# A change to a kernel

A Trainium2 kernel in Tile. Each change is traced through the code before it is run; then its result is given, and at the end why.

## The inputs

From the reference program:

~~~python
D_MODEL = 1024
BATCH = 1
SEQ = 512
DEPTH = 2
HEAD_DIM = 64
ROPE_THETA = 500000.0
ROT_DIMS = HEAD_DIM // 4
NORM_EPS = 1e-6
D_FF = 2816
Q_BLOCK = 128
MASK_BIG = 1e30
NSA_HEADS = 8
NSA_KV_GROUPS = 2
NSA_HPG = NSA_HEADS // NSA_KV_GROUPS
CMP_LEN = 32
CMP_STRIDE = 16
CMP_HIDDEN = 2 * HEAD_DIM
SEL_LEN = 64
SEL_TOPN = 16
SEL_LOCAL = 2
WIN_LEN = 512
DIL_HEADS = 8
DIL_PAIRS = ((128, 1), (512, 4), (2048, 16))
MLA_HEADS = 16
MLA_Q_RANK = 256
MLA_KV_RANK = 128
MLA_NOPE = 64
MLA_ROPE = 32
MLA_V = 64
NSA_Q_W = NSA_HEADS * HEAD_DIM
NSA_KV_W = NSA_KV_GROUPS * HEAD_DIM
NSA_GATE_W = 3 * NSA_HEADS
DIL_W = DIL_HEADS * HEAD_DIM
EVEN_IN_SPLITS = (NSA_Q_W,) + (NSA_KV_W,) * 6 + (NSA_GATE_W,) + (DIL_W,) * 3
EVEN_IN_W = sum(EVEN_IN_SPLITS)
EVEN_OUT_W = NSA_Q_W + DIL_W
MLA_IN_W = MLA_Q_RANK + MLA_KV_RANK + MLA_ROPE
N_EVEN = (DEPTH + 1) // 2
N_ODD = DEPTH // 2
CTX_LEN = 256
GRID_W = 64
N_MIXERS = 3
MIXER_POOL = 0
MIXER_ATTN = 1
MIXER_RET = 2
ATTN_HEADS = 8
def setup_inputs(seed=0):
    out = dict(first_inputs(seed))
    for name, value in second_inputs(seed + 1).items():
        if name != "x":
            out[name + "_2"] = value
    return out
def setup_inputs(seed=0):
    import zlib
    import numpy as np
    out = dict(_drawn_inputs(seed))
    spreads = {}
    factors = {'ffn1_norm': 4.299,
     'ffn2_norm': 4.75,
     'mix_norm': 6.912,
     'nsa_cmp_pos_k': 8.0,
     'nsa_cmp_pos_v': 2.686,
     'mla_q_norm': 8.0,
     'mla_kv_norm': 8.0,
     'final_norm': 2.759,
     'ctx_2': 5.181,
     'ada_b_2': 3.743,
     'pool_b_2': 8.0,
     'pool_scale_2': 3.966,
     'attn_q_gain_2': 8.0,
     'attn_k_gain_2': 8.0,
     'ffn_conv_b_2': 32.722}
    for name, (base, spread) in spreads.items():
        noise = np.random.default_rng([zlib.crc32(name.encode()), seed]).standard_normal(out[name].shape)
        drawn = base * np.exp(spread * noise) if base else spread * noise
        out[name] = jnp.asarray(drawn.astype(out[name].dtype))
    for name, factor in factors.items():
        out[name] = (out[name] * factor).astype(out[name].dtype)
    return out
~~~

## The kernel

This version passes the check below. Parts that the changes do not touch are left out, as marked.

~~~python
import math
from contextlib import ExitStack, contextmanager
import numpy as np
import concourse.bacc as bacc
import concourse.bass as bass
import concourse.tile as tile
from concourse import mybir
from concourse.bass_utils import run_bass_kernel_spmd
F32 = mybir.dt.float32
F32R = mybir.dt.float32r
BF = mybir.dt.bfloat16
I32 = mybir.dt.int32
AF = mybir.ActivationFunctionType
OP = mybir.AluOpType
AX = mybir.AxisListType
PSUM = bass.MemoryType.PSUM
D, S, C, FF = 1024, 512, 256, 2816
KD = D // 128
KF = FF // 128
NB = S // 128
EPS = 1e-6
NEG = -1e30
PARTS = ((0, 8), (8, 16), (16, 22))
EV_GROUPS = (
# ... lines 25 to 31 left out
EV_W = tuple(sum(n for _, n in g) for g in EV_GROUPS)
def _rope_np(theta, pos, dims):
    inv = (np.float32(theta) ** (-np.arange(0, dims, 2, dtype=np.float32) / np.float32(dims))).astype(np.float32)
    ang = pos.astype(np.float32)[:, None] * inv[None, :]
    return np.cos(ang).astype(np.float32), np.sin(ang).astype(np.float32)
def _by_block(t):
    return np.ascontiguousarray(t.reshape(NB, 128, -1).transpose(1, 0, 2))
# ... lines 39 to 58 left out
    cc, sc = _rope_np(10000.0, t % 64, 64)
# ... lines 60 to 78 left out
def _cols(v):
    return np.asarray(v).reshape(-1, 128).T
COLS = {}
def _pack_cols(a):
    parts, at = [], 0
    for name, v in a:
        m = _cols(v)
        COLS[name] = (at, m.shape[1])
        at += m.shape[1]
        parts.append(m)
    return np.ascontiguousarray(np.concatenate(parts, 1))
def _ktiles(w):
    return w.reshape(w.shape[0] // 128, 128, w.shape[1])
def _up(wa, wb):
    k, n = wa.shape
    a = wa.reshape(KD, 128, n // 128, 128).transpose(2, 1, 0, 3)
    b = wb.reshape(KD, 128, n // 128, 128).transpose(2, 1, 0, 3)
    return np.ascontiguousarray(np.stack([a, b], 2)).reshape(n // 128, 128, 2048)
def _pairs(w, k0, k1):
    n = w.shape[1]
    t = w[k0 * 128:k1 * 128].reshape(k1 - k0, 128, n // 256, 2, 128).transpose(2, 1, 3, 0, 4)
    return np.ascontiguousarray(t).reshape(n // 256, 128, 2 * (k1 - k0) * 128)
def _down(w):
    out = np.zeros((12, 128, 2048), w.dtype)
    for i, (k0, k1) in enumerate(PARTS):
        out[4 * i:4 * i + 4, :, :2 * (k1 - k0) * 128] = _pairs(w, k0, k1)
    return out
def _rows(w, cuts):
    out = []
    for at, n in cuts:
        t = _ktiles(w)[:, :, at:at + n]
        out.append(t)
    t = np.concatenate(out, 2)
    k, _, n = t.shape
    h = k // 2
    return np.ascontiguousarray(t.reshape(2, h, 128, n).transpose(0, 2, 1, 3)).reshape(2, 128, h * n)
def pack(i):
# ... lines 116 to 121 left out
    for l in range(2):
        for b in (1, 2):
            up.append(_up(i[f"ffn{b}_w_gate"][l], i[f"ffn{b}_w_up"][l]))
            dn.append(_down(i[f"ffn{b}_w_down"][l]))
    for l in range(2):
        w = i["ffn_w_up_2"][l]
        up.append(_up(w[:, :FF], w[:, FF:]))
        dn.append(_down(i["ffn_w_down_2"][l]))
    o["up"] = np.stack(up)
    o["down"] = np.stack(dn)
# ... lines 132 to 155 left out
    aw = i["ada_w_2"].reshape(2, KD, 128, 24, 256).transpose(0, 3, 2, 1, 4)
    o["adaw"] = np.ascontiguousarray(aw).reshape(2, 24, 128, 2048)
    pk, pv = (i[f"nsa_cmp_pos_{n}"][0].reshape(16, 2, 64).transpose(1, 2, 0).reshape(128, 16) for n in "kv")
    cols = [("f1", i["ffn1_norm"]), ("f2", i["ffn2_norm"]), ("mix", i["mix_norm"]), ("fin", i["final_norm"]),
            ("nw", i["norm_w_2"]), ("pb", i["pool_b_2"]), ("psc", i["pool_scale_2"]), ("ab", i["ada_b_2"]),
            ("mq", i["mla_q_norm"]), ("mkv", i["mla_kv_norm"]),
# ... lines 162 to 166 left out
class Net:
    def __init__(self, tc, aps, ctx):
        self.tc, self.nc, self.a, self.ctx = tc, tc.nc, aps, ctx
        nc = self.nc
        self.cst = ctx.enter_context(tc.tile_pool(name="cst", bufs=1))
        self.wp = ctx.enter_context(tc.tile_pool(name="wp", bufs=1))
        self.act = ctx.enter_context(tc.tile_pool(name="act", bufs=1))
        self.extra, self.later, self.ticks, self.every = [], [], 0, 2
        self.x = []
        for k in range(KD):
            t = self.cst.tile([128, S], F32, name=f"x{k}")
            nc.sync.dma_start(t, aps["xT"][:, k])
            self.x.append(t)
        self.cols = self.cst.tile([128, aps["cols"].shape[1]], F32, name="cols")
        nc.scalar.dma_start(self.cols, aps["cols"])
        self.ident = self.cst.tile([128, 128], F32, name="ident")
        nc.scalar.dma_start(self.ident, aps["ident"])
        self.identr = self.cst.tile([128, 128], F32R, name="identr")
        nc.vector.tensor_copy(self.identr, self.ident)
        self.identb = self.cst.tile([128, 128], BF, name="identb")
        nc.vector.tensor_copy(self.identb, self.ident)
        causal = self.act.tile([128, 128], F32, name="causal", tag="dg", bufs=2)
        nc.scalar.dma_start(causal, aps["causal"])
        self.maskb = self.cst.tile([128, 128], BF, name="maskb")
        nc.vector.tensor_copy(self.maskb, causal)
        self.ones = self.cst.tile([128, 128], F32, name="ones")
        nc.vector.memset(self.ones, 1.0)
        self.mean = self.cst.tile([128, 1], F32, name="mean")
        nc.vector.memset(self.mean, 1.0 / D)
    def col(self, name, i, n=1):
        at, w = COLS[name]
        assert i + n <= w
        return self.cols[:, at + i:at + i + n]
    @contextmanager
    def phase(self, name, **banks):
        with self.psum(name, **banks):
            with self.sbuf(name) as tp:
                yield tp
    @contextmanager
    def psum(self, name, **banks):
        with self.tc.tile_pool(name=name + "_ps", bufs=1, space=PSUM, reuse_waits="tile") as ps:
            self.ps, self.banks = ps, banks
            yield ps
    @contextmanager
    def sbuf(self, name):
        with self.tc.tile_pool(name=name + "_sb", bufs=1, reuse_waits="tile") as tp:
            self.tp = tp
            yield tp
    def bank(self, tag, name=None, dt=F32, n=512):
        return self.ps.tile([128, n], dt, name=name or tag, tag=tag, bufs=self.banks[tag])
    def tmp(self, tag, bufs, n=512, dt=F32, shape=None, name=None):
        return self.tp.tile(shape or [128, n], dt, name=name or tag, tag=tag, bufs=bufs)
    def raw(self, src, n=2048):
        t = self.wp.tile([128, 2048], F32, name="raw", tag="raw", bufs=2)
        self.nc.sync.dma_start(t[:, :n], src)
        return t
    def unit(self, src, n=2048, chunk=1024):
        nc = self.nc
        raw = self.raw(src, n)
        out = []
        for at in range(0, n, chunk):
            m = min(chunk, n - at)
            h = self.wp.tile([128, 1024], F32R, name="whi", tag="whi", bufs=3)
            l = self.wp.tile([128, 1024], F32R, name="wlo", tag="wlo", bufs=3)
            nc.scalar.copy(h[:, :m], raw[:, at:at + m])
            nc.vector.tensor_tensor(l[:, :m], raw[:, at:at + m], h[:, :m], op=OP.subtract)
            out.append((h, l))
        return out, chunk
    @staticmethod
    def blk(u, at, n=128):
        u, chunk = u
        h, l = u[at // chunk]
        at %= chunk
        assert at + n <= chunk
        return h[:, at:at + n], l[:, at:at + n]
    def mm3(self, ps, w, x, start, stop):
        mm = self.nc.tensor.matmul
        mm(ps, w[0], x[0], start=start, stop=False)
        mm(ps, w[0], x[1], start=False, stop=False)
        mm(ps, w[1], x[0], start=False, stop=stop)
    def split(self, h, l, src, scale=None):
        nc = self.nc
        if scale is None:
            nc.scalar.copy(h, src)
            nc.vector.tensor_tensor(l, src, h, op=OP.subtract)
        else:
            nc.scalar.activation(h, src, AF.Copy, scale=scale)
            nc.vector.scalar_tensor_tensor(l, src, scale, h, op0=OP.mult, op1=OP.subtract)
    def rsqrt(self, y, v, tmp):
        nc = self.nc
        nc.vector.tensor_scalar(tmp.bitcast(I32), v.bitcast(I32), 1, None, op0=OP.logical_shift_right)
        nc.vector.tensor_scalar(y.bitcast(I32), tmp.bitcast(I32), -1.0, float(0x5F3759DF), op0=OP.mult, op1=OP.add)
        for _ in range(3):
            nc.vector.tensor_tensor(tmp, y, y, op=OP.mult)
            nc.vector.scalar_tensor_tensor(tmp, tmp, -0.5, v, op0=OP.mult, op1=OP.mult)
            nc.vector.scalar_tensor_tensor(y, tmp, 1.5, y, op0=OP.add, op1=OP.mult)
    def pair(self, k):
        h = self.act.tile([128, S], F32R, name="xh", tag=f"xh{k}")
        l = self.act.tile([128, S], F32R, name="xl", tag=f"xl{k}")
        return h, l
    def squares(self, ss, k, src, scale=1.0):
        nc = self.nc
        if k == 0:
            nc.scalar.activation(ss, src, AF.Square, scale=scale)
        else:
            q = self.act.tile([128, S], F32, name="sq", tag="sq", bufs=2)
            n = src.shape[1]
            nc.scalar.activation(q[:, :n], src, AF.Square, scale=scale)
            nc.vector.tensor_tensor(ss, ss, q[:, :n], op=OP.add)
    def newss(self, n=S):
        t = self.act.tile([128, S], F32, name="ss", tag="ss", bufs=2)
        return t[:, :n]
    def scaled(self, g):
        xs, ss = [None] * KD, []
        def split(k):
            xs[k] = self.pair(k)
            self.split(*xs[k], self.x[k], g(k))
        def sq(k):
            if not ss:
                ss.append(self.newss())
            self.squares(ss[0], k, self.x[k])
        return (xs, ss), split, sq
    def meansq(self, ss, tag="ps", rows=D):
        nc = self.nc
        n = ss.shape[1] // 128
        ps = self.bank(tag, "pr")
        for b in range(n):
            nc.tensor.matmul(ps[:, b:b + 1], ss[:, b * 128:b * 128 + 128], self.mean, start=True, stop=True)
        v = self.act.tile([128, 16], F32, name="rv", tag="rv", bufs=4)
        return ps[:, 0:n], v, n
    def rnorm(self, ss, tag="ps"):
        nc = self.nc
        ps, v, n = self.meansq(ss, tag)
        nc.vector.tensor_scalar(v[:, 0:n], ps, EPS, None, op0=OP.add)
        self.rsqrt(v[:, 4:4 + n], v[:, 0:n], v[:, 8:8 + n])
        return v[:, 4:4 + n]
    def roots(self, ss, ss2):
        nc = self.nc
        r1 = self.rnorm(ss)
        ps, v, n = self.meansq(ss2)
        nc.vector.tensor_tensor(v[:, 0:n], ps, r1, op=OP.mult)
        nc.vector.tensor_tensor(v[:, 0:n], v[:, 0:n], r1, op=OP.mult)
        nc.vector.tensor_scalar(v[:, 0:n], v[:, 0:n], EPS, None, op0=OP.add)
        self.rsqrt(v[:, 4:4 + n], v[:, 0:n], v[:, 8:8 + n])
        nc.vector.tensor_tensor(v[:, 12:12 + n], v[:, 4:4 + n], r1, op=OP.mult)
        return r1, v[:, 12:12 + n]
    def spread(self, r, tag="ps", name="R"):
        nc = self.nc
        n = r.shape[1]
        ps = self.bank(tag, "pR")
        for b in range(n):
            dg = self.act.tile([128, 128], F32, name="dg", tag="dg", bufs=2)
            nc.vector.tensor_scalar(dg, self.ident, r[:, b:b + 1], None, op0=OP.mult)
            nc.tensor.matmul(ps[:, b * 128:b * 128 + 128], self.ones, dg, start=True, stop=True)
        R = self.tmp(name, 1)
        nc.scalar.copy(R[:, :n * 128], ps[:, :n * 128])
        return R[:, :n * 128]
    def swiglu(self, f, op, after):
        nc = self.nc
        xs, ss = op
        with self.phase(f"ffn{f}", ps=8):
            R = None
            wait = []
            def evac(j, pg, pu):
                gt = self.tmp("gt", 3)
                nc.vector.tensor_tensor(gt, pg, R, op=OP.mult)
                nc.scalar.activation(gt, gt, AF.Silu)
                ut = self.tmp("ut", 3)
                nc.vector.tensor_tensor(ut, pu, R, op=OP.mult)
                nc.vector.tensor_tensor(ut, ut, gt, op=OP.mult)
                h = self.tmp("ah", 10, dt=F32R)
                l = self.tmp("al", 10, dt=F32R)
                self.split(h, l, ut)
                al.append((h, l))
            for i, (k0, k1) in enumerate(PARTS):
                al = []
                for j in range(k0, k1):
# ... lines 344 to 346 left out
                        self.mm3(pg, self.blk(u, k * 128), xs[k], k == 0, k == KD - 1)
                    for k in range(KD):
                        self.mm3(pu, self.blk(u, 1024 + k * 128), xs[k], k == 0, k == KD - 1)
                    if j == 0:
                        r = self.rnorm(ss[0])
                        wait = [(j, pg, pu)]
                        continue
                    if j == 1:
                        R = self.spread(r)
                        evac(*wait[0])
                    evac(j, pg, pu)
                    self.tick()
                n = k1 - k0
                for m2 in range(4):
                    u = self.unit(self.a["down"][f, 4 * i + m2, :, :2 * n * 128], 2 * n * 128)
                    for mm in range(2):
                        m = 2 * m2 + mm
                        ps = self.bank("ps", "pd")
                        for k in range(n):
                            self.mm3(ps, self.blk(u, (mm * n + k) * 128), al[k], k == 0, k == n - 1)
                        nc.vector.scalar_tensor_tensor(self.x[m], ps, 0.5, self.x[m], op0=OP.mult, op1=OP.add)
                        if i == 2:
                            for fn in after:
                                fn(m)
                    self.tick()
            self.flush()
            self.totals()
    def tick(self):
        self.ticks += 1
        if self.ticks % self.every == 0:
            self.flush()
            if self.extra:
                self.later = [fn() for fn in self.extra.pop(0)]
    def flush(self):
        for fn in self.later:
            if fn is not None:
                fn()
        self.later = []
    def residual(self, src, moving, after, late, gate=None):
        nc = self.nc
        for m2 in range(4):
            u = self.unit(src[m2])
            for mm in range(2):
                m = 2 * m2 + mm
                ps = self.bank("s", "pd")
                for k in range(KD):
                    self.mm3(ps, self.blk(u, (mm * KD + k) * 128), moving[k], k == 0, k == KD - 1)
                g = 1.0 if gate is None else gate(m)
                nc.vector.scalar_tensor_tensor(self.x[m], ps, g, self.x[m], op0=OP.mult, op1=OP.add)
                for fn in after:
                    fn(m)
        for fn in late:
            for m in range(KD):
                fn(m)
    def rope(self, view, half, tab):
        nc = self.nc
        h = view.shape[1]
        w = 2 * half
        t = self.tmp("ropet", 2, shape=[128, h, w], name="rt")
        u = self.tmp("ropeu", 2, shape=[128, h, w], name="ru")
        def tb(a, b):
            return tab[:, None, a:b].to_broadcast([128, h, b - a])
        nc.vector.tensor_tensor(t, view, tb(0, w), op=OP.mult)
        nc.vector.tensor_tensor(u[:, :, 0:half], view[:, :, half:w], tb(w, w + half), op=OP.mult)
        nc.vector.tensor_tensor(u[:, :, half:w], view[:, :, 0:half], tb(w + half, 2 * w), op=OP.mult)
        nc.vector.tensor_tensor(view, t, u, op=OP.add)
    def project(self, units, n, xs, evac, nb=NB, tag="s"):
        ps = {}
# ... lines 415 to 427 left out
    def units_attention(self, units, scale, skew=3):
        nc = self.nc
        n = len(units)
        def scores(u):
            i, nk = u["i"], 128 * (u["i"] + 1)
            s = self.bank("s", "sc")
            u["qk"](s, i, max(256, nk))
            sm = self.tmp("sm", 8, 4)
            p = self.tmp("P", 4)
            nc.vector.reduce_max(sm[:, 0:1], s[:, :nk], axis=AX.X)
            nc.vector.tensor_scalar(sm[:, 1:2], sm[:, 0:1], -scale, None, op0=OP.mult)
            nc.scalar.activation(p[:, :nk], s[:, :nk], AF.Exp, bias=sm[:, 1:2], scale=scale, accum_out=sm[:, 2:3])
# ... lines 440 to 445 left out
        def turn(u):
            i, nk = u["i"], 128 * (u["i"] + 1)
            t = self.bank("t", "pt")
            for j in range(i + 1):
                nc.tensor.transpose(t[:, j * 128:j * 128 + 128], u["p"][:, j * 128:j * 128 + 128], self.ident)
            pt = self.tmp("PT", 6)
            nc.scalar.copy(pt[:, :nk], t[:, :nk])
            u["pt"] = pt
        def values(ua, ub):
            i = ua["i"]
            if i == 0 and ua["first"]:
                self.obank = self.bank("o", "po")
            for j in range(i + 1):
                for u, lo in ((ua, 0), (ub, 64)):
                    nc.tensor.matmul(self.obank[lo:lo + 64, i * 128:i * 128 + 128], u["v"](j),
                                     u["pt"][:, j * 128:j * 128 + 128],
                                     start=(i == 0 and j == 0 and u["first"]),
                                     stop=(i == NB - 1 and j == i and u["last"]))
            if ub["done"] is not None and i == NB - 1:
                ub["done"](self.obank)
# ... lines 466 to 475 left out
    def store(self, p):
        def done(bank):
            self.o[p] = self.pair(p)
            self.split(*self.o[p], bank)
        return done
    def dup_transpose(self, src, n, dst, b):
        nc = self.nc
        for c0 in range(0, n, 4):
            t = self.bank("t", "tr", F32R)
            m = min(4, n - c0)
            for c in range(m):
                nc.tensor.transpose(t[:, c * 128:c * 128 + 128], src(c0 + c).rearrange("p a d -> p (a d)"), self.identr)
            tv = t.rearrange("p (c t) -> p c t", c=4)[:, :m]
            for d, c in dst(c0, m):
                nc.scalar.copy(d[:, :, b * 128:b * 128 + 128], tv[:, c:c + d.shape[1]])
    def even(self, op, after, late):
# ... lines 492 to 494 left out
        SC = 0.125
        self.o = [None] * KD
        with self.phase("ev", s=4, t=2, o=2) as keep:
            rp = keep.tile([128, NB, 32], F32, name="rp")
            nc.scalar.dma_start(rp, a["ropep"])
            cneg = keep.tile([128, NB, 32], F32, name="cneg")
            nc.scalar.dma_start(cneg, a["cmpneg"])
            cone = keep.tile([128, NB, 32], F32, name="cone")
            nc.scalar.dma_start(cone, a["cmpone"])
            gates = keep.tile([128, NB, 24], F32, name="gates")
            VN = [keep.tile([128, 256], F32, name=f"vn{b}") for b in range(NB)]
            tq, tk, tv = [[keep.tile([128, 512], F32, name=f"t{n}{b}") for b in range(NB)] for n in "qkv"]
            kcT = keep.tile([128, 2, 32], F32, name="kcT")
            VB = keep.tile([128, 2, 2, 128], F32, name="VB")
            nc.vector.memset(VB, 0.0)
            QT = [keep.tile([128, 2, S], F32R, name="QT", tag="QT", bufs=4) for _ in range(4)]
            KT = [keep.tile([128, 2, 2, S], F32R, name="KT", tag="KT", bufs=2) for _ in range(2)]
# ... lines 512 to 514 left out
                def scale_into(dst, ps, b, n=512):
                    nc.scalar.activation(dst, ps[:, :n], AF.Copy, scale=r[:, b:b + 1])
                def ev0(b, ps):
                    nonlocal r
                    if r is None:
                        r = self.rnorm(ss[0], "t")
                    g0[b] = self.tmp("g0", 4)
                    scale_into(g0[b], ps, b)
                    v = g0[b][:, 0:384].rearrange("p (h d) -> p h d", d=64)
                    self.rope(v[:, :, 0:16], 8, rp[:, b])
                def ev1(b, ps):
                    g1[b] = self.tmp("g1", 4)
                    scale_into(g1[b], ps, b)
                    v = g1[b].rearrange("p (h d) -> p h d", d=64)
                    self.rope(v[:, :, 0:16], 8, rp[:, b])
                def ev2(b, ps):
                    scale_into(VN[b], ps, b, 256)
                    nc.scalar.activation(gates[:, b], ps[:, 256:280], AF.Copy, scale=r[:, b:b + 1])
                def ev3(b, ps):
                    scale_into(tq[b], ps, b)
                    self.rope(tq[b].rearrange("p (h d) -> p h d", d=64)[:, :, 0:16], 8, rp[:, b])
                def ev4(b, ps):
                    scale_into(tk[b], ps, b)
                    self.rope(tk[b].rearrange("p (h d) -> p h d", d=64)[:, :, 0:16], 8, rp[:, b])
                def ev5(b, ps):
                    scale_into(tv[b], ps, b)
                def units(g):
                    n = EV_W[g]
                    return [a["evin"][2 * g + i, :, :4 * n] for i in range(2)]
# ... lines 544 to 571 left out
                def post1():
                    for b in range(NB):
                        for g in range(2):
                            qs = self.tmp("qs", 2, shape=[128, 4, 2, 64], dt=F32R)
                            v = g1[b][:, 256 * g:256 * g + 256].rearrange("p (h d) -> p h d", d=64)
                            self.split(qs[:, :, 0], qs[:, :, 1], v)
                            self.dup_transpose(lambda c: qs[:, c], 4,
                                               lambda c0, m, g=g: [(QT[2 * g], 0), (QT[2 * g + 1], 2)], b)
# ... lines 580 to 624 left out
            with self.sbuf("ev_b") as tp:
                dl = self.act.tile([128, 512], F32, name="dl", tag="sq", bufs=2)
                nc.scalar.dma_start(dl, a["dil"])
                dmask = [tp.tile([128, 640], F32R, name=f"dm{i}") for i in range(2)]
# ... lines 629 to 632 left out
                def compressed(b):
# ... lines 634 to 652 left out
                    return sc
                def compressed_turn(b, sc):
                    t = self.bank("t", "ct")
                    for g in range(2):
                        nc.tensor.transpose(t[:, g * 128:g * 128 + 128],
                                            sc[:, 4 * g:4 * g + 4].rearrange("p h n -> p (h n)"), self.ident)
                    for g in range(2):
                        nc.scalar.copy(PTc[g][:, b * 128:b * 128 + 128], t[:, g * 128:g * 128 + 128])
# ... lines 661 to 667 left out
                def causal_qk(q, kh, kl):
                    def qk(s, i, n):
                        qb = q[:, i * 128:i * 128 + 128]
                        nc.tensor.matmul(s[:, :n], qb, kh[:, :n], start=True, stop=False)
                        nc.tensor.matmul(s[:, :n], qb, kl[:, :n], start=False, stop=False)
                        nc.tensor.matmul(s[:, i * 128:i * 128 + 128], self.identb, self.maskb, start=False, stop=True)
                    return qk
                def dil_qk(q, kh, kl):
                    def qk(s, i, n):
                        qb = q[:, i * 128:i * 128 + 128]
                        nc.tensor.matmul(s[:, :n], qb, kh[:, :n], start=True, stop=False)
                        nc.tensor.matmul(s[:, :n], qb, kl[:, :n], start=False, stop=False)
                        m = (3 - i) * 128
                        nc.tensor.matmul(s[:, :n], self.identr, dmask[0][:, m:m + n], start=False, stop=False)
                        nc.tensor.matmul(s[:, :n], self.identr, dmask[1][:, m:m + n], start=False, stop=True)
                    return qk
# ... lines 684 to 686 left out
                    def done(bank, p=p, g=g):
                        nc.tensor.matmul(bank, VB[:, g, p % 2], PTc[g], start=False, stop=True)
                        self.store(p)(bank)
# ... lines 690 to 698 left out
                def prep(p):
                    qt = keep.tile([128, 2, S], F32R, name="QT", tag="QT", bufs=4)
                    kt = keep.tile([128, 2, 2, S], F32R, name="KT", tag="KT", bufs=2)
# ... lines 702 to 727 left out
    def mla(self, op, after, late):
# ... lines 729 to 733 left out
        with self.phase("ml", s=4, t=2, o=2) as keep:
            rm = keep.tile([128, NB, 64], F32, name="rm")
            nc.scalar.dma_start(rm, a["ropem"])
            kr = keep.tile([128, NB, 2, 32], F32R, name="kr")
            cT = [[keep.tile([128, S], F32R, name=f"cT{c}{hl}") for hl in range(2)] for c in range(3)]
# ... lines 739 to 742 left out
                def ev(b, ps):
                    nonlocal r
                    if r is None:
                        r = self.rnorm(ss[0], "t")
                    t[b] = self.tmp("mt", 4, 416)
                    nc.scalar.activation(t[b], ps[:, :416], AF.Copy, scale=r[:, b:b + 1])
                    self.rope(t[b][:, None, 384:416], 16, rm[:, b])
                    self.split(kr[:, b, 0], kr[:, b, 1], t[b][:, 384:416])
                    for c, (at, n) in enumerate(((0, 256), (256, 128))):
                        j = self.tmp("junk", 2, 256)
                        nc.scalar.activation(j[:, :n], t[b][:, at:at + n], AF.Square, scale=n ** -0.5,
                                             accum_out=st[:, 4 * c + b:4 * c + b + 1])
# ... lines 755 to 766 left out
            with self.sbuf("ml_b") as tp:
                tok, V, job = {}, {}, {}
                def at(c, b):
                    return tuple(x[:, b * 128:b * 128 + 128] for x in cT[c])
# ... lines 771 to 809 left out
                def qk(p, hh):
                    def fn(s, i, n):
                        big = job[p]
                        qb = slice(i * 128, i * 128 + 128)
                        mm = nc.tensor.matmul
                        mm(s[:, :n], big[:, 0, 0, hh, qb], big[:, 1, 0, hh, :n], start=True, stop=False)
                        mm(s[:, :n], big[:, 0, 1, hh, qb], big[:, 1, 0, hh, :n], start=False, stop=False)
                        mm(s[:, :n], big[:, 0, 0, hh, qb], big[:, 1, 1, hh, :n], start=False, stop=False)
                        mm(s[:, qb], self.identb, self.maskb, start=False, stop=True)
                    return fn
                units = []
                for p in range(8):
                    for i in range(NB):
                        for hh in range(2):
                            h4 = 2 * (p % 2) + hh
                            units.append(dict(
                                i=i, qk=qk(p, hh), gate=None,
                                v=lambda j, p=p, h4=h4: V[p // 2, j][:, 64 * h4:64 * h4 + 64],
                                first=True, last=True, done=self.store(p) if hh == 1 else None))
                prep(0)
                for p in range(1, 8):
                    units[8 * p - 8]["pre"] = lambda p=p: prep(p)
                self.units_attention(units, scale)
            self.residual(a["mlaout"], self.o, after, late)
    def silu_small(self, dst, src):
        nc = self.nc
        nc.scalar.activation(dst, src, AF.Silu)
    def ada_setup(self, pool):
        nc = self.nc
        self.sc = [self.cst.tile([128, KD], F32, name=f"silu{i}") for i in range(2)]
        for i, n in enumerate(("c", "cc")):
            nc.scalar.activation(self.sc[i], self.col(n, 0, KD), AF.Silu)
        self.mod = [self.cst.tile([128, 48], F32, name=f"mod{i}") for i in range(4)]
        parts = {}
        sel = self.cst.tile([128, 32], F32, name="sel")
        nc.scalar.dma_start(sel, self.a["sel"])
        def gather(l, j):
            raw = self.tmp("adaw", 1, 2048)
            nc.sync.dma_start(raw, self.a["adaw"][l, j])
            for c in range(2):
                if l == 1 and c == 1 and j >= 8:
                    continue
                acc = self.tmp("adaacc", 2, 256)
                for k in range(KD):
                    w = raw[:, 256 * k:256 * k + 256]
                    s = self.sc[c][:, k:k + 1]
                    if k == 0:
                        nc.vector.tensor_scalar(acc, w, s, None, op0=OP.mult)
                    else:
                        nc.vector.scalar_tensor_tensor(acc, w, s, acc, op0=OP.mult, op1=OP.add)
                t = self.tmp("adat", 1, 256)
                nc.vector.transpose(t, acc)
                if (l, c) not in parts:
                    parts[l, c] = [self.tmp("adapart", 4, 192), j, j]
                p = parts[l, c]
                p[2] = j + 1
                nc.vector.reduce_sum(p[0][:, 8 * j:8 * j + 8], t.rearrange("p (b j) -> p b j", j=32),
                                     axis=AX.X)
        def totals():
            for (l, c), (p, j0, j1) in parts.items():
                ps = self.bank("ps", "pa")
                r = p.rearrange("p (c q) -> p q c", q=4)
                lo, hi = 2 * j0, 2 * j1
                for q in range(4):
                    nc.tensor.matmul(ps[32 * q:32 * q + 32, lo:hi], sel, r[:, q, lo:hi], start=True, stop=True,
                                     tile_position=(0, 32 * q))
                nc.vector.tensor_tensor(self.mod[2 * l + c][:, lo:hi], ps[:, lo:hi],
                                        self.col("ab", 48 * l + lo, hi - lo), op=OP.add)
            parts.clear()
        self.totals = totals
        self.extra += [[lambda l=l, j=j: gather(l, j)] for l in range(2) for j in range(24)]
    def mods(self, i, j):
        return lambda k: self.mod[i][:, 8 * j + k:8 * j + k + 1]
    def gain(self, name, l, j, i, extra=None):
        nc = self.nc
        t = self.cst.tile([128, KD], F32, name=name)
        nc.vector.scalar_tensor_tensor(t, self.mod[i][:, 8 * j:8 * j + 8], 1.0, self.col("nw", l * KD, KD),
                                       op0=OP.add, op1=OP.mult)
        if extra is not None:
            nc.vector.tensor_tensor(t, t, extra, op=OP.mult)
        return lambda k: t[:, k:k + 1]
    def modulate(self, dst, x, R, A, sh):
        nc = self.nc
        n = x.shape[1]
        xr = self.tmp("xr", 2, n)
        nc.vector.tensor_tensor(xr, x, R, op=OP.mult)
        nc.scalar.activation(dst[0], xr, AF.Identity, bias=sh, scale=A)
        nc.vector.tensor_scalar(xr, xr, A, sh, op0=OP.mult, op1=OP.add)
        nc.vector.tensor_tensor(dst[1], xr, dst[0], op=OP.subtract)
    def cpair(self, k):
        return [self.cp.tile([128, C], F32R, name=f"c{n}", tag=f"c{n}{k}") for n in "hl"]
    def pool_operand(self, k, x, R, A, sh, dst):
# ... lines 902 to 908 left out
        nc.vector.tensor_tensor(xr, x, R, op=OP.mult)
        nc.vector.tensor_scalar(hp[:, 8:n + 8], xr, A, sh, op0=OP.mult, op1=OP.add)
        s, j0, d = hp, 8 - w // 2, 1
        while d < w:
            m = n + w - 2 * d
            t = self.tmp("win", 3, n + 16)
            nc.vector.tensor_tensor(t[:, :m], s[:, j0:j0 + m], s[:, j0 + d:j0 + d + m], op=OP.add)
            s, j0, d = t, 0, 2 * d
        for e, lo in ((0, 0), (1, n - 8)):
# ... lines 918 to 921 left out
    def pool_out(self, ops, n, sg, bsg, resid, after):
        nc = self.nc
        u = self.unit(self.a["poolw"])
        for m in range(KD):
            ps = self.bank("ps", "pp")
            for k in range(2):
                self.mm3(ps[:, :n], self.blk(u, ((m // 2 * 2 + k) * 2 + m % 2) * 128), ops[m // 2 * 2 + k], k == 0, k == 1)
            t = self.tmp("xr", 2, n)
            nc.scalar.activation(t, ps[:, :n], AF.Identity, bias=bsg(m), scale=sg(m))
            nc.vector.tensor_tensor(resid[m], resid[m], t, op=OP.add)
            for fn in after:
                fn(m)
    def pool_gains(self, name, i):
        nc = self.nc
        t = self.cst.tile([128, 2, KD], F32, name=name)
        nc.vector.tensor_tensor(t[:, 0], self.mod[i][:, 16:24], self.col("psc", 0, KD), op=OP.mult)
        nc.vector.tensor_tensor(t[:, 1], t[:, 0], self.col("pb", 0, KD), op=OP.mult)
        return (lambda m: t[:, 0, m:m + 1]), (lambda m: t[:, 1, m:m + 1])
    def ssq(self, src):
        ss = []
        def sq(k):
            if not ss:
                n = src[k].shape[1]
                ss.append(self.newss() if n == S else self.cp.tile([128, n], F32, name="css", tag="css", bufs=2))
            self.squares(ss[0], k, src[k])
        return ss, sq
    def conv_ffn(self, l, streams, after):
        nc = self.nc
        with self.phase(f"cf{l}", ps=8):
            W = sum(st["n"] for st in streams)
            def conv(ps, n, m, dst):
                nc.scalar.activation(dst, ps[:, :n], AF.Identity, bias=self.col("cb", 44 * l + m),
                                     scale=self.col("cw", (3 * l + 1) * 44 + m))
                nc.vector.scalar_tensor_tensor(dst[:, 1:n], ps[:, 0:n - 1], self.col("cw", 3 * l * 44 + m),
                                               dst[:, 1:n], op0=OP.mult, op1=OP.add)
                nc.vector.scalar_tensor_tensor(dst[:, 0:n - 1], ps[:, 1:n], self.col("cw", (3 * l + 2) * 44 + m),
                                               dst[:, 0:n - 1], op0=OP.mult, op1=OP.add)
            for i, (k0, k1) in enumerate(PARTS):
# ... lines 960 to 980 left out
                for m2 in range(4):
                    u = self.unit(self.a["down"][4 + l, 4 * i + m2, :, :2 * n2 * 128], 2 * n2 * 128)
                    for mm in range(2):
                        m = 2 * m2 + mm
                        at = 0
                        for st in streams:
# ... lines 987 to 994 left out
                            if i == 2:
                                for fn in st["after"]:
                                    fn(m)
    def context(self):
        nc = self.nc
        a = self.a
        self.cps = ExitStack()
        self.cp = cp = self.cps.enter_context(
            self.tc.tile_pool(name="second", bufs=1, reuse_waits="tile", side="right"))
        self.ctx_tiles = ctx = [cp.tile([128, C], F32, name=f"ctx{k}") for k in range(KD)]
        self.edge = cp.tile([128, 64], F32, name="edge")
        self.hc = hc = [None] * KD
        box = {}
        def load():
            for k in range(KD):
                nc.sync.dma_start(ctx[k], a["ctxT"][:, k])
            nc.sync.dma_start(self.edge, a["edge"])
            box["g1"] = self.gain("cg1", 0, 1, 1)
            box["g2"] = self.gain("cg2", 1, 4, 1)
            box["sg"] = self.pool_gains("csg", 1)
        def stats():
            cs, sq = self.ssq(ctx)
            for k in range(KD):
                sq(k)
            box["ss"] = cs[0]
        def root():
            box["r"] = self.rnorm(box["ss"])
        def wide():
            box["R"] = self.spread(box["r"], name="Rc")
            box["ops"] = []
        def operand(k):
            box["ops"].append(self.cpair(k))
            self.pool_operand(k, ctx[k], box["R"], box["g1"](k), self.mods(1, 0)(k), box["ops"][k])
        def mix():
            self.pool_out(box["ops"], C, *box["sg"], ctx, ())
        def mod(k):
            hc[k] = self.cpair(k)
            self.modulate(hc[k], ctx[k], box["R"], box["g2"](k), self.mods(1, 3)(k))
        def shift():
            w = self.raw(a["poolw"])
            ps = [self.bank("ps", "psh") for _ in range(2)]
            for g in range(4):
                for k in range(2):
                    nc.tensor.matmul(ps[g // 2][0:1, 256 * (g % 2):256 * (g % 2) + 256], self.mods(0, 0)(2 * g + k),
                                     w[:, (2 * g + k) * 256:(2 * g + k) * 256 + 256], start=k == 0, stop=k == 1)
            row = self.tmp("shrow", 1, 1024)
            for i in range(2):
                nc.scalar.copy(row[0:1, 512 * i:512 * i + 512], ps[i][0:1])
            box["row"] = row
        def shift2():
            self.shw = cp.tile([128, 1024], F32, name="shw")
            for i in range(2):
                ps = self.bank("ps", "psb")
                nc.tensor.matmul(ps, self.ones[0:1, :], box["row"][0:1, 512 * i:512 * i + 512], start=True, stop=True)
                nc.scalar.copy(self.shw[:, 512 * i:512 * i + 512], ps)
        self.extra = [[load], [stats], [root], [wide]]
        self.extra += [[lambda k=k: operand(k)] for k in range(KD)]
        self.extra += [[mix], [stats], [root], [wide]]
        self.extra += [[lambda k=k: mod(k), lambda k=k: mod(k + 1)] for k in range(0, KD, 2)]
        self.extra += [[shift], [shift2]]
    def second(self, op, fin):
        nc = self.nc
        a = self.a
        assert not self.extra
        if True:
            xa, ss1 = op
# ... lines 1061 to 1067 left out
            with self.phase("pool", ps=8) as tp:
                band = tp.tile([128, 12, 144], F32, name="band")
                nc.scalar.dma_start(band, a["band"].rearrange("p (v n) -> p v n", v=12))
                u = self.unit(a["poolw"])
                zt = [tp.tile([128, 1024], F32, name=f"z{b}") for b in range(NB)]
# ... lines 1073 to 1085 left out
                for half, z in ((0, zt), (1, zp)):
                    for b in range(NB):
                        nc.vector.scalar_tensor_tensor(zt[b][:, 512 * half:512 * half + 512], z[b][:, 0:512], v[:, b:b + 1],
                                                       self.shw[:, 512 * half:512 * half + 512],
                                                       op0=OP.mult, op1=OP.add)
                R1 = self.spread(r1, name="Rb")
                xs_, sq = self.ssq(self.x)
                y = []
                for m in range(KD):
# ... lines 1095 to 1097 left out
                    ps = self.bank("ps", "pp")
                    parts = [(b, 128 * b, 128 * b + 128) for b in range(NB)]
                    parts += [(b, 128 * b + 128, 128 * b + 136) for b in range(NB - 1)]
                    parts += [(b, 128 * b - 8, 128 * b) for b in range(1, NB)]
                    for i, (b, lo, hi) in enumerate(parts):
                        vr, o = 3 * (m // 2) + (0, 1, 1, 2)[b], max(0, 128 * b - 8)
                        nc.tensor.matmul(ps[:, lo:hi], zt[b][:, 128 * m:128 * m + 128], band[:, vr, lo - o:hi - o],
                                         start=i == 0, stop=i == len(parts) - 1)
                    nc.vector.scalar_tensor_tensor(self.x[m], ps, sg(m), self.x[m], op0=OP.mult, op1=OP.add)
                    sq(m)
                R = self.spread(self.rnorm(xs_[0]))
# ... lines 1109 to 1120 left out
            with self.phase("an", ps=8):
                R = self.spread(self.rnorm(cs[0]))
# ... lines 1123 to 1126 left out
                R = self.spread(self.rnorm(xs_[0]))
# ... lines 1128 to 1135 left out
            with self.phase("fn", ps=8):
                R = self.spread(self.rnorm(xs_[0]))
# ... lines 1138 to 1141 left out
            def out(m):
                nc.sync.dma_start(a["out_0_dram"][:, m], self.x[m])
# ... lines 1144 to 1173 left out
    def attend(self, hx, hc, after):
# ... lines 1175 to 1178 left out
        NK = S + C
        with self.sbuf("at") as keep, ExitStack() as self.ctx2:
            ra = keep.tile([128, NB, 256], F32, name="ra")
            nc.scalar.dma_start(ra, a["ropea"])
            gn = keep.tile([128, 256], F32, name="gn")
            nc.scalar.dma_start(gn, a["gains"].to_broadcast([128, 256]))
            KT = [keep.tile([128, 2, NK], F32R, name=f"KTa{i}") for i in range(2)]
            VT = [[keep.tile([128, 256], F32R, name=f"va{b}{i}") for i in range(2)] for b in range(6)]
            def turn(t, h, dst, col):
                hl = self.tmp("hl", 2, shape=[128, 2, 4, 128], dt=F32R)
                self.split(hl[:, 0, :h], hl[:, 1, :h], t.rearrange("p (h d) -> p h d", h=h))
                for i in range(2):
                    ps = self.bank("t", "tr", F32R)
                    for c in range(h):
                        nc.tensor.transpose(ps[:, c * 128:c * 128 + 128], hl[:, i, c], self.identr)
                    nc.scalar.copy(dst[i][:, :, col:col + 128], ps[:, :h * 128].rearrange("p (h t) -> p h t", h=h))
            kt = {}
            with self.psum("ata", s=6, t=2):
                def evkv(b, ps):
                    kt[b] = keep.tile([128, 256], F32, name=f"kt{b}")
                    nc.scalar.copy(kt[b], ps[:, 0:256])
                    self.split(VT[b][0], VT[b][1], ps[:, 256:512])
# ... lines 1201 to 1214 left out
                qpool = self.ctx2.enter_context(self.tc.tile_pool(name="atq", bufs=1, reuse_waits="tile"))
                QT = [[qpool.tile([128, 4, S], F32R, name=f"QTa{g}{i}") for i in range(2)] for g in range(2)]
                with self.sbuf("ata"):
                    def postkv():
                        self.head_norm([kt[b] for b in range(6)], 2, gn[:, 128:256])
                        for b in range(6):
                            if b < NB:
                                self.axial(kt[b].rearrange("p (h d) -> p h d", h=2), ra[:, b])
                            turn(kt[b], 2, KT, 128 * b)
                    qt = {}
                    def evq(g):
                        def fn(b, ps):
                            qt[g, b] = self.tmp("qt", 5)
                            nc.scalar.copy(qt[g, b], ps)
                        return fn
                    def postq(g):
                        self.head_norm([qt[g, b] for b in range(NB)], 4, gn[:, 0:128])
                        for b in range(NB):
                            self.axial(qt[g, b].rearrange("p (h d) -> p h d", h=4), ra[:, b])
                            turn(qt[g, b], 4, QT[g], 128 * b)
# ... lines 1235 to 1239 left out
            with self.psum("atb", s=2, t=2, o=2), self.sbuf("atb") as tp:
# ... lines 1241 to 1268 left out
                def values(u):
                    h, i = u["h"], u["i"]
                    g = h // 4
                    if i == 1:
                        self.obank = self.bank("o", "po")
                    ob = self.obank[:, 256 * (i // 2):256 * (i // 2) + 256]
                    for j in range(6):
                        v = tuple(z[:, 128 * g:128 * g + 128] for z in VT[j])
                        self.mm3(ob, v, tuple(z[:, j] for z in u["pt"]), j == 0, j == 5)
                    if i == 3:
                        self.store(h)(self.obank)
                units = [dict(h=h, i=i) for h in range(8) for i in range(NB)]
                n = len(units)
                for k in range(n + 3):
# ... lines 1283 to 1286 left out
                    v = k - 3
                    if 0 <= v < n and v % 2 == 1:
                        values(units[v])
            with self.psum("atc", s=8):
                self.residual(a["awo"], self.o, after, (), gate=self.mods(2, 2))
def emit(tc, aps, stop=None):
    with ExitStack() as ctx:
        net = Net(tc, aps, ctx)
        net.stop = stop
        nc = tc.nc
        def norm(name, l):
            return lambda k: net.col(name, l * KD + k)
        op, f, q = net.scaled(norm("f1", 0))
        for k in range(KD):
            f(k)
            q(k)
        net.ada_setup(None)
        def steps(op):
            nxt, f, q = net.scaled(norm("mix", 0))
            yield net.swiglu(0, op, (f, q))
            op = nxt
            nxt, f, q = net.scaled(norm("f2", 0))
            yield net.even(op, (q,), (f,))
            op = nxt
            nxt, f, q = net.scaled(norm("f1", 1))
            yield net.swiglu(1, op, (f, q))
            op = nxt
            nxt, f, q = net.scaled(norm("mix", 1))
            yield net.swiglu(2, op, (f, q))
            op = nxt
            nxt, f, q = net.scaled(norm("f2", 1))
            yield net.mla(op, (q,), (f,))
            op = nxt
            net.context()
            net.every = 1
            gx = net.gain("xg1", 0, 1, 0, net.col("fin", 0, KD))
            nxt, f, q = net.scaled(gx)
            s2 = []
            def q2(k):
                if not s2:
                    s2.append(net.newss())
                net.squares(s2[0], k, net.x[k], net.col("fin", k))
            yield net.swiglu(3, op, (f, q, q2))
            yield net.second(nxt, s2)
        for i, _ in enumerate(steps(op)):
            if stop is not None and i + 1 >= min(stop, 7):
                break
        if stop is not None:
            for k in range(KD):
                nc.sync.dma_start(aps["out_0_dram"][:, k], net.x[k])
def kernel(**inputs):
    arrays = pack(inputs)
    nc = bacc.Bacc("TRN2", target_bir_lowering=False, num_devices=1)
    aps = {}
    for name, v in arrays.items():
        aps[name] = nc.dram_tensor(name, v.shape, mybir.dt.from_np(v.dtype), kind="ExternalInput").ap()
    aps["out_0_dram"] = nc.dram_tensor("out_0_dram", (128, KD, S), F32, kind="ExternalOutput").ap()
    with tile.TileContext(nc) as tc:
        emit(tc, aps)
    r = run_bass_kernel_spmd(nc, [arrays], core_ids=[0])
    y = np.asarray(r.results[0]["out_0_dram"])
    return np.ascontiguousarray(y.transpose(2, 1, 0)).reshape(1, S, D)
~~~

## The check

Each version is built for the chip and then run in the instruction-level simulator with its race detector on. The run must end, and the outputs must be finite and agree with the reference within bounds. A version can fail by a data race, a semaphore race, a deadlock, NaN or inf, wrong values, a read of memory that it has not written, or a refusal by the build. The simulator fills memory that was never written with NaN and refuses most reads of bytes that still belong to an earlier tile. Tile gives a tile its slot at its first write; tiles of one tag take their slots in the order in which the code first writes them, while other ready work may be reordered; a deadlock over slots is found when the kernel is built.

## Change 1, to the kernel above

~~~diff
--- before.py
+++ after.py
@@ -171,7 +171,7 @@
         self.cst = ctx.enter_context(tc.tile_pool(name="cst", bufs=1))
         self.wp = ctx.enter_context(tc.tile_pool(name="wp", bufs=1))
         self.act = ctx.enter_context(tc.tile_pool(name="act", bufs=1))
-        self.extra, self.later, self.ticks, self.every = [], [], 0, 2
+        self.extra, self.left = [], 0
         self.x = []
         for k in range(KD):
             t = self.cst.tile([128, S], F32, name=f"x{k}")
@@ -327,6 +327,7 @@
         with self.phase(f"ffn{f}", ps=8):
             R = None
             wait = []
+            self.left = KF + 8
             def evac(j, pg, pu):
                 gt = self.tmp("gt", 3)
                 nc.vector.tensor_tensor(gt, pg, R, op=OP.mult)
@@ -368,20 +369,16 @@
                         if i == 2:
                             for fn in after:
                                 fn(m)
-                    self.tick()
-            self.flush()
+                    if i < 2:
+                        self.tick()
             self.totals()
     def tick(self):
-        self.ticks += 1
-        if self.ticks % self.every == 0:
-            self.flush()
-            if self.extra:
-                self.later = [fn() for fn in self.extra.pop(0)]
-    def flush(self):
-        for fn in self.later:
-            if fn is not None:
+        self.left -= 1
+        if self.extra:
+            for fn in self.extra.pop(0)[1:]:
                 fn()
-        self.later = []
+        if self.extra and self.left and self.extra[0][0] is not None:
+            self.extra[0][0]()
     def residual(self, src, moving, after, late, gate=None):
         nc = self.nc
         for m2 in range(4):
@@ -843,28 +840,29 @@
         parts = {}
         sel = self.cst.tile([128, 32], F32, name="sel")
         nc.scalar.dma_start(sel, self.a["sel"])
-        def gather(l, j):
-            raw = self.tmp("adaw", 1, 2048)
-            nc.sync.dma_start(raw, self.a["adaw"][l, j])
-            for c in range(2):
-                if l == 1 and c == 1 and j >= 8:
-                    continue
-                acc = self.tmp("adaacc", 2, 256)
-                for k in range(KD):
-                    w = raw[:, 256 * k:256 * k + 256]
-                    s = self.sc[c][:, k:k + 1]
-                    if k == 0:
-                        nc.vector.tensor_scalar(acc, w, s, None, op0=OP.mult)
-                    else:
-                        nc.vector.scalar_tensor_tensor(acc, w, s, acc, op0=OP.mult, op1=OP.add)
-                t = self.tmp("adat", 1, 256)
-                nc.vector.transpose(t, acc)
-                if (l, c) not in parts:
-                    parts[l, c] = [self.tmp("adapart", 4, 192), j, j]
-                p = parts[l, c]
-                p[2] = j + 1
-                nc.vector.reduce_sum(p[0][:, 8 * j:8 * j + 8], t.rearrange("p (b j) -> p b j", j=32),
-                                     axis=AX.X)
+        raws = {}
+        def load(l, j):
+            raws[l, j] = self.tmp("adaw", 1, 2048)
+            nc.sync.dma_start(raws[l, j], self.a["adaw"][l, j])
+        def gather(l, j, c):
+            if (l, j) not in raws:
+                load(l, j)
+            raw = raws[l, j]
+            acc = self.tmp("adaacc", 2, 256)
+            for k in range(KD):
+                w = raw[:, 256 * k:256 * k + 256]
+                s = self.sc[c][:, k:k + 1]
+                if k == 0:
+                    nc.vector.tensor_scalar(acc, w, s, None, op0=OP.mult)
+                else:
+                    nc.vector.scalar_tensor_tensor(acc, w, s, acc, op0=OP.mult, op1=OP.add)
+            t = self.tmp("adat", 1, 256)
+            nc.vector.transpose(t, acc)
+            if (l, c) not in parts:
+                parts[l, c] = [self.tmp("adapart", 4, 192), j, j]
+            p = parts[l, c]
+            p[2] = j + 1
+            nc.vector.reduce_sum(p[0][:, 8 * j:8 * j + 8], t.rearrange("p (b j) -> p b j", j=32), axis=AX.X)
         def totals():
             for (l, c), (p, j0, j1) in parts.items():
                 ps = self.bank("ps", "pa")
@@ -877,7 +875,11 @@
                                         self.col("ab", 48 * l + lo, hi - lo), op=OP.add)
             parts.clear()
         self.totals = totals
-        self.extra += [[lambda l=l, j=j: gather(l, j)] for l in range(2) for j in range(24)]
+        for l in range(2):
+            for j in range(24):
+                self.extra.append((lambda l=l, j=j: load(l, j), lambda l=l, j=j: gather(l, j, 0)))
+                if l == 0 or j < 8:
+                    self.extra.append((None, lambda l=l, j=j: gather(l, j, 1)))
     def mods(self, i, j):
         return lambda k: self.mod[i][:, 8 * j + k:8 * j + k + 1]
     def gain(self, name, l, j, i, extra=None):
@@ -1047,11 +1049,11 @@
                 ps = self.bank("ps", "psb")
                 nc.tensor.matmul(ps, self.ones[0:1, :], box["row"][0:1, 512 * i:512 * i + 512], start=True, stop=True)
                 nc.scalar.copy(self.shw[:, 512 * i:512 * i + 512], ps)
-        self.extra = [[load], [stats], [root], [wide]]
-        self.extra += [[lambda k=k: operand(k)] for k in range(KD)]
-        self.extra += [[mix], [stats], [root], [wide]]
-        self.extra += [[lambda k=k: mod(k), lambda k=k: mod(k + 1)] for k in range(0, KD, 2)]
-        self.extra += [[shift], [shift2]]
+        self.extra = [(None, load), (None, stats), (None, root), (None, wide)]
+        self.extra += [(None, lambda k=k: operand(k)) for k in range(KD)]
+        self.extra += [(None, mix), (None, stats), (None, root), (None, wide)]
+        self.extra += [(None, lambda k=k: mod(k), lambda k=k: mod(k + 1)) for k in range(0, KD, 2)]
+        self.extra += [(None, shift), (None, shift2)]
     def second(self, op, fin):
         nc = self.nc
         a = self.a
@@ -1318,7 +1320,6 @@
             yield net.mla(op, (q,), (f,))
             op = nxt
             net.context()
-            net.every = 1
             gx = net.gain("xg1", 0, 1, 0, net.col("fin", 0, KD))
             nxt, f, q = net.scaled(gx)
             s2 = []
~~~

### Trace

1. The diff, hunk by hunk.
 - `__init__`: `later`, `ticks` and `every` go; `left` comes.
 - `swiglu`: `self.left = KF + 8` at phase start; ticks after the down projection only for `i < 2`; the closing `flush` goes.
 - `tick`: pops one entry and runs its elements from 1 on, then may run element 0 of the next entry as a preload.
 - `ada_setup`: `gather(l, j)` becomes `load(l, j)` (tag `adaw`, bufs 1, 8 KiB per partition) and `gather(l, j, c)`, joined by a dictionary `raws`.
 - The `extra` list: `(load, gather 0)` and `(None, gather 1)` entries.
 - `context`: the same functions as tuples with `None` in front.
 - `emit`: `every = 1` goes.

2. Tick counts. In `swiglu`, `j == 0` ends in `continue`, so part 0 ticks for j = 1..7 (7) and 4 times after `down`: 11. Part 1 gives 8 + 4 = 12, total 23. Part 2 gives 6 and none after `down`: 29. `left` starts at 22 + 8 = 30, so after the last tick it is 1. The guard `self.left` is therefore never zero inside a phase, and the last tick can still preload.

3. Entry counts. For l = 0 there are 48 entries, index 2j being `(load, gather(0,j,0))` and 2j+1 being `(None, gather(0,j,1))`. For l = 1, j < 8 gives 16 entries (48..63), and j = 8..23 gives 16 (64..79). The total is 80. Three phases run before `net.context()` replaces the list: 87 ticks cover 80 entries, so no modulation column is skipped. The context list has 4 + 8 + 4 + 4 + 2 = 22 entries against 29 ticks of `swiglu(3)`; `assert not self.extra` holds.

4. Do the context functions keep their order? `pop(0)[1:]` runs `load` from `(None, load)`, and both `mod` calls from a three-element tuple. Element 0 is always `None`, so no preload happens. `box["ss"]`, `box["r"]` and `box["R"]` are written in earlier ticks of the same phase. `R` comes from `self.tmp` with tag `Rc`, used and read inside `ffn3`. This closes.

5. First trips of `swiglu(0)`. Tick 1 pops entry 0: `gather(0,0,0)` finds no key and loads, then accumulates. Entry 1 has `None`, so no preload. Tick 2 runs `gather(0,0,1)` on the same `raw`, then preloads `raws[0,1]`. Tag `adaw` has one slot; the new DMA waits for both gathers over `raws[0,0]`, all written earlier in the code. Tick 3 runs `gather(0,1,0)` on the preloaded tile. This is sound inside one phase.

6. `acc` has 2 slots, `adat` has 1, and each is used up inside the call that makes it. Operands are the old ones: fp32 SBUF tiles with `[128,1]` scalars on VectorE. Nothing new for the engine.

7. `adapart`: bufs 4. `parts` is cleared by `totals()` inside each phase, so its tiles do not cross phases. In ffn1 the keys are (0,1), (0,0), (1,0), (1,1): four slots. `totals` reads only columns `2*j0 .. 2*j1` for j values gathered in that phase, with each (l, c) consecutive in j, so no unwritten columns are read.

8. Does `raws` cross phases in the same way without being cleared? `raws` lives in `ada_setup` and is never emptied. Tick 29 of `swiglu(0)` pops index 28: `gather(0,14,0)`. Its source is `raws[0,14]`, preloaded at tick 28 through `self.tp`, which is the pool `ffn0_sb`. Next is index 29, `(None, gather(0,14,1))`, so nothing is preloaded at tick 29. The phase then ends: `totals()`, and `with self.sbuf(name)` exits.

9. The next tick is the first of `swiglu(1)`, after the whole of `even`. It pops index 29 and runs `gather(0,14,1)`. The test `(l, j) not in raws` is false, because (0,14) is a key. So `raw = raws[0,14]` is the tile of the closed pool `ffn0_sb`, and eight VectorE instructions read its 2048 columns.

10. Could the second phase boundary also cross? `swiglu(1)` pops 29..57. Index 57 is 48 + 9, `gather(1,4,1)`. After it, `extra[0]` is index 58, `(load(1,5), ...)`, and `left` is 1, so `load(1,5)` allocates and fills a tile in `ffn1_sb` on the last tick. `swiglu(2)` then begins with `gather(1,5,0)` reading it, with `gather(1,5,1)` after it: a second crossing, this one through the count of step 2.

11. Consequence of the first crossing. Between the phases, `even` opens `ev_sb` with large persistent tiles: `tq`, `tk`, `tv` alone are 12 tiles of 2 KiB, plus `QT` at 4 × 4 KiB and `KT` at 2 × 8 KiB. They take the space `ffn0_sb` gave back. A tile's release depends on all its accessors, including the late gather. With `reuse_waits="tile"`, an `ev` tile over `raws[0,14]` can start only once `gather(0,14,1)` has read it.

12. Can that gather run early, ahead of `even`? It writes `acc`, a tile of `ffn1_sb`, whose space was in turn `ev_sb`'s; that tile waits for `ev` tiles to be released. The `ev` tiles wait for the release of `raws[0,14]`. The gather waits on `even`, and `even` on the gather: a cycle over space, which the build would find. If closing the pool instead freed the tile without counting the later reader, the gather would read bytes overwritten by `even`, a read of another tile's data. The printed lines do not show which rule the builder applies; the release that counts all accessors favours the cycle.

13. Weighing. The counts of steps 2 and 3 make the crossing certain on every schedule, and no line reloads `raws[0,14]`. The cycle is met first, when the kernel is built; a read of foreign bytes in the simulator is the second candidate, and wrong modulation values the third. The forecast is a deadlock over slots.

Verdict before the run: it deadlocks (chance of passing: 4 in 100).

### Result

The version deadlocked.

~~~text
DeadlockException: Deadlock detected!
Tile pj_3106 (needed by I-3107, InstMatmult from kernel.py::244) is waiting for a slot of tag 's' of pool 'ev_ps' (bufs=4); all of that tag's slots are held by pj_2936, pj_2949, pj_2962, pj_2975.
Tile whi_3164 (needed by I-3166, InstTensorCopy from kernel.py::231) is waiting for a slot of tag 'whi' (without tag= or offset=, a tile's tag is its name) of pool 'wp' (bufs=3); all of that tag's slots are held by whi_3098, whi_3102, whi_3160.
Tile raw_3310 (needed by I-3311, InstDMACopy from kernel.py::221) is waiting for a slot of tag 'raw' (without tag= or offset=, a tile's tag is its name) of pool 'wp' (bufs=2); all of that tag's slots are held by raw_3158, raw_3248.
If the tiles on a line above must be live at the same time, raise bufs= for their tag or give some of them another tag.
  line 1345, in kernel: with tile.TileContext(nc) as tc:
~~~

## Trying a fix

Steps 8 to 12 found it: `raws[0,14]` is read after `ffn0_sb` closes, so its space never comes free for `even`. The message shows the stall there: pj_3106 lacks an `ev_ps` slot, held by pj_2936 to pj_2975. The patch removes step 10's second crossing, of (1,5), too.

~~~diff
--- before.py
+++ after.py
@@ -328,5 +328,5 @@
             R = None
             wait = []
-            self.left = KF + 8
+            self.left = KF + 7
             def evac(j, pg, pu):
                 gt = self.tmp("gt", 3)
@@ -875,4 +875,5 @@
                                         self.col("ab", 48 * l + lo, hi - lo), op=OP.add)
             parts.clear()
+            raws.clear()
         self.totals = totals
         for l in range(2):
~~~

`totals` now empties `raws` before each pool closes, so `gather(0,14,1)` reloads inside `ffn1_sb`. With 29 as the start, the last tick leaves `left` at 0 and no tile is preloaded for (1,5) that the next phase would discard. The 80 entries still fit in 87 ticks, and `adaw` keeps one slot. The remaining risk is a fault in the context functions or in left-out lines that the build error hid; it looks small. Chance of passing: 90 in 100.

The patched version passed the check.

The run confirms that the patched lines build and that values agree in the simulator; the patched version was not run on a chip. It cures the fault: every reader of an `adaw` tile now falls in the phase that loads it. It gives up one preload, of (1,5), and loads (0,14) twice. Neither hunk was run alone, so neither is proven by itself. That the held space was what `even` needed rests on placement, which the message does not print.

## Why change 1 failed

The deciding rule is Tile's for a pool opened with `reuse_waits="tile"` on the bytes of a closed pool: each of its tiles waits for the last use of the tiles written earlier on its bytes. That last use counts late readers too, here `gather(0,14,1)`, which stands after `even` in the code. Before the change, `gather(l, j)` loaded `raw` and ran both values of `c` in one call, so no reader could outlive the pool.

On a chip. The build stops while the instructions are being ordered, so no program exists and nothing reaches a chip.

The trace in hindsight. The cause was reached before the run. Step 9 decided it, resting on the 29 ticks of step 2 and the pop order of step 8, and steps 11 and 12 carried it to the cycle.

Step 12 left open whether the pool's close would free the tile without its late reader; the deadlock settles that in favour of the cycle. The overlap in step 11 was an inference about placement, and the message shows only what was blocked behind it. The crossing of step 10 is absent in the patched version: `left` reaches 0 on the last tick of `swiglu(1)`, so `load(1,5)` waits for `swiglu(2)`. The crossing of step 9 needs the other hunk, since the phase still ends between the two gathers of (0,14) and only the emptied `raws` makes the second one load afresh. By the printed code `raws.clear()` alone would end the crossing of step 10 as well, since `gather(1,5,0)` would then load afresh; the new count only keeps the last tick from loading a tile that nobody reads.

To carry over. Where work is preloaded or split over steps that share a tile, and a hand-set counter guards the pool's end, count the steps that really run, `continue` paths included. Then look for a step after the last one in each pool that still reads a tile of that pool through a saved handle. Such a reader holds the tile's space, and the build deadlocks where the reader itself depends on work that waits for that space. A load by the last step does no such harm if its handle is dropped before the next step.
